# A change to a kernel

A Trainium2 kernel in raw Bass. Each change is traced through the code before it is run; then its result is given, and at the end why.

## The inputs

From the reference program:

~~~python
D_MODEL = 1024
BATCH = 1
SEQ = 512
DEPTH = 2
CHUNK = 64
MEM_LEN = 256
EPS = 1e-6
NEG_INF = -1e30
A_Q_HEADS = 8
A_KV_HEADS = 2
A_HEAD_DIM = 64
A_WINDOW = 128
A_WIN_CHUNKS = A_WINDOW // CHUNK
A_WIDTH = A_Q_HEADS * A_HEAD_DIM
B_HEADS = 4
B_KEY_DIM = 128
B_VAL_DIM = 128
B_WIDTH = B_HEADS * B_VAL_DIM
ROT_BASE = 10000.0
C_WIDTH = D_MODEL
C_CONV = 3
X_HEADS = 4
X_HEAD_DIM = D_MODEL // X_HEADS
EVEN_SPLITS = (A_WIDTH,
               A_KV_HEADS * A_HEAD_DIM,
               A_KV_HEADS * A_HEAD_DIM,
               A_WIDTH,
               B_HEADS * B_KEY_DIM,
               B_HEADS * B_KEY_DIM,
               B_WIDTH,
               B_WIDTH)
EVEN_IN = sum(EVEN_SPLITS)
EVEN_SPLIT_POINTS = tuple(int(p) for p in np.cumsum(EVEN_SPLITS)[:-1])
MIX_WIDTH = A_WIDTH + B_WIDTH
ODD_IN = 4 * C_WIDTH
N_EVEN = (DEPTH + 1) // 2
N_ODD = DEPTH // 2
DEPTH_2 = 1
POOL_WINDOWS = (2, 4, 8, 16)
POOL_GROUPS = 4
POOL_GROUP_DIM = D_MODEL // 8
MLA_HEADS = 8
def setup_inputs(seed=0):
    out = dict(first_inputs(seed))
    for name, value in second_inputs(seed + 1).items():
        if name != "x":
            out[name + "_2"] = value
    return out
def setup_inputs(seed=0):
    import zlib
    import numpy as np
    out = dict(_drawn_inputs(seed))
    spreads = {}
    factors = {'e_norm': 3.01,
     'e_sink': 64.0,
     'o_norm': 2.917,
     'o_conv_b': 3.846,
     'c_norm': 8.0,
     'c_mem_norm': 8.0,
     'gate_b_2': 6.28,
     'q_norm_g_2': 5.214,
     'kv_norm_g_2': 5.827,
     'mem_norm_g_2': 8.0,
     'b_router_group_2': 64.0,
     'b_router_expert_2': 31.384,
     'pool_scale_2': 8.0,
     'ffn_norm_g_2': 4.813}
    for name, (base, spread) in spreads.items():
        noise = np.random.default_rng([zlib.crc32(name.encode()), seed]).standard_normal(out[name].shape)
        drawn = base * np.exp(spread * noise) if base else spread * noise
        out[name] = __import__('jax').numpy.asarray(drawn.astype(out[name].dtype))
    for name, factor in factors.items():
        out[name] = (out[name] * factor).astype(out[name].dtype)
    return out
~~~

## The kernel

This version passes the check below. Parts that the changes do not touch are left out, as marked.

~~~python
from contextlib import ExitStack
import numpy as np
import concourse.bass as bass
from concourse import mybir
F32 = mybir.dt.float32
F32R = mybir.dt.float32r
I32 = mybir.dt.int32
ALU = mybir.AluOpType
ACT = mybir.ActivationFunctionType
AX = mybir.AxisListType
P = 128
T = 512
TT = T // P
D = 1024
KT = D // P
MEM = 256
MT = MEM // P
# ... lines 18 to 20 left out
RING = 3
BANKS = 4
# ... lines 23 to 53 left out
UNIT0, ACC0, RELEASE = {}, {}, []
# ... lines 55 to 71 left out
def build(nc, stream, x_in, mem_in, mem2_in, vectors, tables, decay, window, causal, pool_edge, positions, ident_in,
          router_w, router_b, iota_in, slot_in, before_in, w_gu, w_dn, out):
    ctx = ExitStack()
    with ctx:
        def sb(name, shape, dt=F32):
            return ctx.enter_context(nc.sbuf_tensor(name, shape, dt))
        def sem(name):
            return ctx.enter_context(nc.semaphore(name))
        w_ring = sb("w_ring", [P, RING, D])
        hi_ring = sb("hi_ring", [P, RING, D], F32R)
        lo_ring = sb("lo_ring", [P, RING, D], F32R)
        X = sb("X", [P, KT, T])
        xa_hi = sb("xa_hi", [P, KT, T], F32R)
        xa_lo = sb("xa_lo", [P, KT, T], F32R)
        yb_hi = sb("yb_hi", [P, KT, T], F32R)
        yb_lo = sb("yb_lo", [P, KT, T], F32R)
        cm_hi = sb("cm_hi", [P, 5 * T], F32R)
        cm_lo = sb("cm_lo", [P, 5 * T], F32R)
        U = sb("U", [P, KT, T])
        arena = sb("arena", [P, 11264])
        sumsq = sb("sumsq", [P, T])
        RB = sb("RB", [P, T])
        RBm = sb("RBm", [P, MEM])
        sq = sb("sq", [P, 2, T])
        ident = sb("ident", [P, P])
        ones = sb("ones", [P, P])
# ... lines 98 to 102 left out
        eps = sb("eps", [P, 1])
# ... lines 104 to 111 left out
        G = ps("G", [P, BANKS, T])
        S = ps("S", [P, 2, T])
        TR = ps("TR", [P, T])
        O = ps("O", [P, T])
        def V(name, j):
            return vec[:, VECTORS[name][0] + j:VECTORS[name][0] + j + 1]
        def A(lo, *shape):
            n = int(np.prod(shape))
            v = arena[:, lo:lo + n]
            if len(shape) == 2:
                v = v.rearrange("p (a b) -> p a b", a=shape[0])
            return v
# ... lines 124 to 127 left out
        landed = [sem(f"unit_landed{i}") for i in range(RING)]
# ... lines 129 to 137 left out
        col_full = sem("norm_cols")
        col_root = sem("norm_root")
        diag = sem("norm_diag")
        bc_full = sem("norm_bc")
        rb_ready = sem("norm_ready")
        gate_done = sem("gate_done")
        y_ready = sem("y_ready")
        y_high = sem("y_high")
        y_low = sem("y_low")
        s_full = sem("score_full")
        s_max = sem("score_max")
        s_exp = sem("score_exp")
        s_norm = sem("score_norm")
        t_full = sem("prob_t")
        pt_ready = sem("prob_t_ready")
        o_full = sem("o_full")
        o_free = sem("o_free")
        dve_order = sem("dve_order")
        sd_ready = sem("decayed_ready")
        sd_full = sem("decay_scores")
        rsq = sem("ret_square")
# ... lines 159 to 165 stand in the diff
        edge_land = sem("edge_landed")
        pos_land = sem("positions_landed")
        consts = sem("consts")
# ... lines 169 to 216 left out
        YB = {}
# ... lines 218 to 221 left out
        YL = {}
# ... lines 223 to 231 left out
        GB = {}
# ... lines 233 to 240 left out
        bv = A(4096, 4, T)
        swaP, swaPT = A(6144, 2, T), A(7168, 2, T)
        decayT = A(1024, 4, T)
        retSD = A(6144, 4, T)
        ret_root, ret_rinv = A(3072, T), A(3584, T)
        e_gs, e_y32, e_gl = A(8192, 2, T), A(9216, 2, T), A(10240, 2, T)
        bq, bk = U[:, 0:4, :], U[:, 4:8, :]
        Umem = U[:, 0:4, :].rearrange("p a (b c) -> p (a b) c", c=MEM)
        xk, xv = A(0, KT, MEM), A(2048, 2, D)
        xP, xPT = A(4096, 2, T), [A(5120, 4, T), A(7168, 4, T)]
# ... lines 251 to 259 left out
        mP, mPT = A(8064, 2, T), A(9088, 4, T)
        qn, kn = U[:, 0:4, :], U[:, 4:8, :]
        b_gl, b_gs, b_tmp = A(8064, 2, T), A(9088, 2, T), A(10112, T)
# ... lines 263 to 271 stand in the diff
        r_t = [A(512 + 128 * i, 4, 32) for i in range(8)]
        r_s = [A(1536 + 4 * i, 4) for i in range(16)]
        gu_w = [A(4096, KT, 512), A(0, KT, 512)]
# ... lines 275 to 277 left out
        before = A(10624, P)
# ... lines 279 to 284 left out
        sel_t = [yb_hi[:, 2 + i, :] for i in range(2)]
        ys_hi = yb_hi[:, 4:6, :]
        ys_lo = yb_hi[:, 6:8, :]
# ... lines 288 to 303 stand in the diff
                    sp.wait_ge(low, r * RING + (s + 1 - RING))
                    sp.dma_start(w_ring[:, s, :],
                                 stream[bass.ds(r * RING + s, 1)].rearrange("a p n -> (a p) n")
                                 ).then_inc(landed[s], 16)
            sp.wait_ge(evac, ACC0["g_mem"] + 16)
            sp.dma_start(gu_w[0], w_gu[0]).then_inc(ex_gu[0], 16)
            sp.dma_start(dn_w[0], w_dn[0]).then_inc(ex_dn[0], 16)
            sp.wait_ge(low, UNITS_PADDED)
            sp.dma_start(dn_w[1], w_dn[1]).then_inc(ex_dn[1], 16)
            sp.wait_ge(flag, 1)
            sp.dma_start(gu_w[1], w_gu[1]).then_inc(ex_gu[1], 16)
            def pair_loads(it, r):
                for e in range(2):
                    sp.wait_ge(gu_full, it * 2 + (e - 1))
                    sp.dma_start(gu_w[e], w_gu[bass.ds(r * 2 + e, 1)].rearrange("a p k n -> (a p) k n")
                                 ).then_inc(ex_gu[e], 16)
                sp.wait_ge(dn_full, it * 2)
# ... lines 321 to 329 left out
            for f in range(KT):
                sp.wait_ge(fin, f + 1)
                sp.dma_start(out[:, f, :], U[:, f, :]).then_inc(stored, 16)
            sp.wait_ge(stored, 16 * KT)
        @block.gpsimd
        def _(pool):
            nc.gpsimd.memset(ones[:, :], 1.0).then_inc(consts, 1)
            nc.gpsimd.memset(eps[:, :], EPS).then_inc(consts, 1)
            def lows(first, last):
                with pool.Fori(first // RING, last // RING) as r:
                    for s in range(RING):
                        pool.wait_ge(high, r * RING + (s + 1))
                        nc.gpsimd.tensor_tensor(lo_ring[:, s, :], w_ring[:, s, :], hi_ring[:, s, :],
                                                ALU.subtract).then_inc(low, 1)
            lows(0, UNITS_PADDED)
# ... lines 345 to 351 stand in the diff
                    m = state["high"]
                    act.wait_ge(landed[m % RING], 16 * (m // RING + 1))
                    if m >= RING:
                        kind, value = RELEASE[m - RING]
                        act.wait_ge(full if kind == "full" else used, value)
                    nc.scalar.activation(hi_ring[:, m % RING, :], w_ring[:, m % RING, :], ACT.Copy).then_inc(high, 1)
                    state["high"] += 1
            def unit_done(name, i):
                highs_through(UNIT0[name] + i + RING)
            def norm_tile(name, f, src, gain, dst, ready):
                i, base, sbase, n, w, split = NB[name]
                act.wait_ge(*ready)
                if base + f >= 2:
                    act.wait_ge(ssq, base + f - 1)
                if f == 0 and i > 0:
                    act.wait_ge(bc_full, i)
                nc.scalar.activation(sq[:, (base + f) % 2, 0:w], src, ACT.Square).then_inc(xsq, 1)
                if split:
                    nc.scalar.activation(dst, src, ACT.Identity, scale=gain).then_inc(xhi, 1)
            def norm_root(name, width):
                i, _, _, n, w, _ = NB[name]
                act.wait_ge(col_full, i + 1)
                nc.scalar.activation(root[:, 0:w // P], O[:, 0:w // P], ACT.Sqrt, bias=eps[:, :],
                                     scale=1.0 / width).then_inc(col_root, 1)
            def exps(u, heads, width, scale, probs, sink=False):
# ... lines 377 to 379 left out
                for h in range(heads):
                    i = nc.scalar.activation(probs[:, u % 2, h * width:(h + 1) * width],
                                             S[:, u % 2, h * width:(h + 1) * width], ACT.Exp,
                                             bias=nb[:, u % 2, h:h + 1], scale=scale,
# ... lines 384 to 386 left out
                i.then_inc(s_exp, 1)
# ... lines 388 to 393 left out
            def high_of(ready, src, dst):
                act.wait_ge(*ready)
                nc.scalar.activation(dst, src, ACT.Copy).then_inc(y_high, 1)
# ... lines 397 to 405 stand in the diff
                    unit_done(name, i)
            def swa_exp(u):
                t = u % TT
                exps(u, 2, P if t == 0 else 2 * P, 64 ** -0.5, swaP, sink=True)
            def swa_copy(u):
# ... lines 411 to 437 stand in the diff
                norm_root(name, D)
            def residual(stage, norm, gain, split=True):
# ... lines 440 to 445 left out
            def cross(i, norm):
                for name, k in ((f"k{i}", 8), (f"v{i}a", 4), (f"v{i}b", 4), (f"q{i}", 8)):
                    for j in range(k):
                        unit_done(name, j)
                        if name[0] == "k" and j == 0:
                            norm_root(norm, D)
                base = SU[f"x{i}"]
# ... lines 453 to 470 stand in the diff
            norm_root("o", D)
            for f in range(KT):
# ... lines 473 to 502 left out
            for half in range(2):
                for name, k in ((f"uv{half}", 1), (f"uk{half}", 1), (f"uq{half}", 3)):
                    for j in range(k):
                        unit_done(name, j)
# ... lines 507 to 525 stand in the diff
            unit_done("pool_w", 0)
            for g in range(4):
                high_of((evac, ACC0["pool_w"] + g + 1), p_y32[:, g % 2, :], yb_hi[:, 4 + g, :])
            def branch(stage, g0, bias):
                for f in range(0, KT, 2):
                    for e in range(2):
# ... lines 532 to 541 stand in the diff
            base = SU["x2"]
# ... lines 543 to 553 stand in the diff
                        high_of((o_full, OB["x2"] + j + 1), O[:, :], yb_hi[:, j, :])
            branch("g_mem", GB["mem"], "gate_b2")
# ... lines 556 to 565 left out
            for i in range(2 * TT):
                act.wait_ge(tm_full, i + 1)
                t, c = divmod(i, 2)
                nc.scalar.activation(tok_hi[:, t, c * T:(c + 1) * T], G[:, i % BANKS, :], ACT.Copy).then_inc(tm_hi, 1)
# ... lines 570 to 575 left out
            def take_tokens(it, b):
# ... lines 577 to 580 left out
                nc.scalar.activation(sel_t[b], TR[:, :], ACT.Copy).then_inc(st_ready, 1)
            def pair(it, b, more=True):
                act.wait_ge(gu_full, it * 2 + 2)
                nc.scalar.activation(silu_g, O[:, 0:2 * P], ACT.Silu).then_inc(eh_silu, 1)
                act.wait_ge(ws_ready, it + 1)
                for c in range(2):
                    act.wait_ge(dn_full, it * 2 + (c + 1))
                    nc.scalar.activation(ys_hi[:, c, :], G[:, 2 + c, :], ACT.Copy,
                                         scale=wslot[:, b:b + 1]).then_inc(ys_h, 1)
# ... lines 590 to 608 left out
        def _(dve):
            dve.wait_ge(consts, 2)
            dve.wait_ge(boot, 80)
# ... lines 612 to 617 left out
            def do(ins):
                note(ins)
                settle()
            def norm_tile(name, f, src, gain, hi, lo):
                i, base, sbase, n, w, split = NB[name]
                if split:
                    dve.wait_ge(xhi, sbase + f + 1)
                    nc.vector.scalar_tensor_tensor(lo, src, gain, hi, ALU.mult, ALU.subtract).then_inc(xlo, 1)
                dve.wait_ge(xsq, base + f + 1)
                if f == 0:
                    if i:
                        dve.wait_ge(col_full, i)
                    nc.vector.tensor_copy(sumsq[:, 0:w], sq[:, (base + f) % 2, 0:w]).then_inc(ssq, 1)
                else:
                    dve.wait_ge(ssq, base + f)
                    nc.vector.tensor_tensor(sumsq[:, 0:w], sumsq[:, 0:w], sq[:, (base + f) % 2, 0:w],
                                            ALU.add).then_inc(ssq, 1)
            def norm_cols(name, dst):
                i, _, _, n, w, _ = NB[name]
                dve.wait_ge(col_root, i + 1)
                do(nc.vector.reciprocal(dst[:, 0:w // P], root[:, 0:w // P]))
                for t in range(w // P):
                    ins = nc.vector.tensor_scalar(sq[:, 0, t * P:(t + 1) * P], ident[:, :], dst[:, t:t + 1], None,
                                                  ALU.mult)
                    if t < w // P - 1:
                        note(ins)
                ins.then_inc(diag, 1)
            def norm_bc(name, dst):
                i, _, _, n, w, _ = NB[name]
                dve.wait_ge(bc_full, i + 1)
                nc.vector.tensor_copy(dst[:, 0:w], TR[:, 0:w]).then_inc(rb_ready, 1)
                dve.wait_ge(rb_ready, i + 1)
# ... lines 650 to 654 left out
            def scaled(a, dst, by, w=T):
                take(a)
                nc.vector.tensor_tensor(dst, G[:, a % BANKS, 0:w], by, ALU.mult).then_inc(evac, 1)
            def by_token(a, dst, col):
                take(a)
                nc.vector.tensor_scalar(dst, G[:, a % BANKS, 0:T], col, None, ALU.mult).then_inc(evac, 1)
# ... lines 661 to 701 left out
            def normalise(u, heads, width, probs, sink=False):
                dve.wait_ge(s_exp, u + 1)
# ... lines 704 to 712 left out
                ins.then_inc(s_norm, 1)
            yl = {"high": 0, "low": 0}
            def low_of(src, hi, lo, signal):
# ... lines 716 to 722 stand in the diff
            norm_end("e", rc, RB)
            note(nc.vector.tensor_tensor(cosT, cosT, RB[:, :], ALU.mult))
# ... lines 725 to 731 left out
            nc.vector.tensor_tensor(ak[64:P, 1, :], G[64:P, a % BANKS, :], RB[64:P, :], ALU.mult).then_inc(evac, 1)
# ... lines 733 to 748 left out
            def swa_max(u):
                j, t = divmod(u, TT)
# ... lines 751 to 788 stand in the diff
                norm_end(name, rcm, RBm)
            def residual(stage, norm, gain):
                for f in range(KT):
                    a = ACC0[stage] + f
                    take(a)
                    nc.vector.tensor_tensor(X[:, f, :], X[:, f, :], G[:, a % BANKS, :], ALU.add).then_inc(evac, 1)
# ... lines 795 to 799 left out
            dve.wait_ge(mem_land[0], 16)
            mem_norm("m0", Umem, "m_norm0")
            residual("e_out", "c0", "c_norm0")
            def cross(i, norm):
# ... lines 804 to 810 left out
                for j in range(KT):
                    scaled(ACC0[f"q{i}"] + j, U[:, j, :], RB[:, :])
                base = SU[f"x{i}"]
# ... lines 814 to 825 stand in the diff
            do(nc.vector.memset(c_z[:, 0:2], 0.0))
            for f in range(KT):
# ... lines 828 to 839 left out
                dve.wait_ge(gate_done, g + 1)
                nc.vector.tensor_tensor(c_y32[:, f % 2, :], c_cv, c_gs[:, g % 2, :], ALU.mult).then_inc(y_ready, 1)
                low_of(c_y32[:, f % 2, :], yb_hi[:, f, :], yb_lo[:, f, :], y_low)
            dve.wait_ge(mem_land[1], 16)
# ... lines 844 to 896 left out
            for half in range(2):
                if half:
                    dve.wait_ge(o_full, 24 + 4)
# ... lines 900 to 905 left out
                for e in range(2):
                    a = ACC0[f"uq{half}"] + 4 + 2 * e
                    take(a + 1)
                    nc.vector.tensor_tensor(sq[:, 0, :], G[:, a % BANKS, :], cosq, ALU.mult).then_inc(evac, 1)
                    do(nc.vector.tensor_tensor(sq[:, 1, :], G[:, (a + 1) % BANKS, :], sinq, ALU.mult))
                    dve.wait_ge(evac, a + 1)
                    nc.vector.tensor_tensor(qrope[:, e, :], sq[:, 0, :], sq[:, 1, :], ALU.add).then_inc(evac, 1)
                    dve.wait_ge(evac, a + 2)
# ... lines 914 to 927 stand in the diff
                scaled(a, b_gl[:, g % 2, :], RB[:, :])
                dve.wait_ge(gate_done, g + 1)
# ... lines 930 to 935 stand in the diff
            settle()
            for g in range(4):
# ... lines 938 to 950 left out
                nc.vector.tensor_tensor(y[:, 0:16], y[:, 0:16], pu[:, 16:32], ALU.subtract).then_inc(y_ready, 1)
# ... lines 952 to 958 left out
            def branch(stage, g0, last=False):
                for f in range(0, KT, 2):
# ... lines 961 to 963 left out
                    for e in range(2):
                        dve.wait_ge(gate_done, g0 + f + e + 1)
# ... lines 966 to 970 left out
                        if last:
                            ins.then_inc(y_ready, 1)
                            dve.wait_ge(y_ready, YB["merged"] + f + e + 1)
# ... lines 974 to 981 stand in the diff
                by_token(ACC0["v2"] + m, v2t[:, m, :], rcm[:, m:m + 1])
            for j in range(4):
                scaled(ACC0["xq"] + j, q2[:, j, :], RB[:, :])
            base = SU["x2"]
# ... lines 986 to 995 stand in the diff
                        low_of(O[:, :], yb_hi[:, j, :], yb_lo[:, j, :], o_free)
            branch("g_mem", GB["mem"], last=True)
# ... lines 998 to 1067 left out
            def take_tokens(it, b):
                dve.wait_ge(ws_full, it + 1)
                nc.vector.tensor_copy(wslot[0:SLOTS, b:b + 1], O[0:SLOTS, 0:1]).then_inc(ws_half, 1)
# ... lines 1071 to 1124 left out
        def _(pe):
            pe.wait_ge(consts, 2)
            pe.wait_ge(boot, 80)
            def mm(*args, **kw):
                return nc.tensor.matmul(*args, **kw)
# ... lines 1130 to 1135 left out
            def bank_free(a):
                if a >= BANKS:
                    pe.wait_ge(evac, a - BANKS + 1)
            def unit_ready(n):
                pe.wait_ge(low, n + 1)
            def tile(name, i, hi, lo, w=T, acc=None, k0=0, k=KT, part=0, ready=None):
                n = UNIT0[name] + i
                a = ACC0[name] + i if acc is None else acc
                unit_ready(n)
                bank_free(a)
                for kk in range(k):
                    if ready:
                        pe.wait_ge(*ready(kk))
                    b = part * k + kk
                    ins = three(G[:, a % BANKS, 0:w], n, slice(b * P, (b + 1) * P), hi[:, k0 + kk, 0:w],
                                lo[:, k0 + kk, 0:w], kk == 0, kk == k - 1)
                ins.then_inc(full, 1)
# ... lines 1153 to 1170 left out
            def norm_cols(name):
                i, base, _, n, w, _ = NB[name]
                pe.wait_ge(ssq, base + n)
                for t in range(w // P):
                    ins = mm(O[:, t:t + 1], sumsq[:, t * P:(t + 1) * P], ones[:, 0:1], start=True, stop=True)
                ins.then_inc(col_full, 1)
            def norm_bc(name):
                i, _, _, _, w, _ = NB[name]
                pe.wait_ge(diag, i + 1)
                mm(TR[:, 0:w], ones[:, :], sq[:, 0, 0:w], start=True, stop=True).then_inc(bc_full, 1)
            def norm(name):
                norm_cols(name)
                norm_bc(name)
# ... lines 1184 to 1186 left out
            def transposed(u, probs, blocks):
                pe.wait_ge(s_norm, u + 1)
# ... lines 1189 to 1194 left out
            def scores_free(u):
                if u >= 2:
                    pe.wait_ge(s_exp, u - 1)
# ... lines 1198 to 1218 left out
            def swa_scores(u):
                j, t = divmod(u, TT)
                scores_free(u)
                k0 = max(0, t - 1) * P
                w = P if t == 0 else 2 * P
                for h in range(2):
                    ins = mm(S[:, u % 2, h * w:(h + 1) * w], aq[:, j, t * P:(t + 1) * P], ak[:, h, k0:k0 + w],
                             start=True, stop=True)
                ins.then_inc(s_full, 1)
            def swa_values(u):
                j, t = divmod(u, TT)
                pe.wait_ge(pt_ready, u + 1)
                if t == 0 and j:
                    pe.wait_ge(y_ready, j)
# ... lines 1233 to 1237 left out
                                 swaPT[:, u % 2, b * P:(b + 1) * P], start=b == 0, stop=b == 2 * len(kts) - 1)
                if t == TT - 1:
                    ins.then_inc(o_full, 1)
# ... lines 1241 to 1282 stand in the diff
                    if j == 0:
                        norm_cols(norm_name)
                    if j == 1:
# ... lines 1286 to 1293 left out
                ob = {0: 8, 1: 16}[i]
                def scores(u):
                    hp, t = divmod(u, TT)
                    scores_free(base + u)
                    for h in range(2):
                        for d in range(2):
                            j = 2 * (2 * hp + h) + d
# ... lines 1301 to 1324 stand in the diff
            norm_cols("o")
            tile("conv", 1, xa_hi, xa_lo)
# ... lines 1327 to 1334 stand in the diff
            tile("qd", 0, xa_hi, xa_lo, ready=low_ready("mix"))
            norm_cols("mix")
            tile("qd", 1, xa_hi, xa_lo)
# ... lines 1338 to 1347 left out
            for half in range(2):
# ... lines 1349 to 1365 left out
                pe.wait_ge(evac, ACC0[f"uq{half}"] + 8)
                def scores(u):
                    h, t = divmod(u, TT)
                    hh = h % 4
                    q, w = slice(t * P, (t + 1) * P), P * (t + 1)
                    scores_free(base + u)
                    s = S[:, (base + u) % 2, 0:w]
# ... lines 1373 to 1382 stand in the diff
                        if h:
                            pe.wait_ge(o_free, 16 + h)
                        for kt in range(TT):
                            ins = mm(O[:, kt * P:T], vh[:, kt, (h % 4) * P:(h % 4 + 1) * P], mPT[:, kt, kt * P:T],
                                     start=kt == 0, stop=kt == TT - 1)
                        ins.then_inc(o_full, 1)
            for f in range(KT):
                tile("br_mla", 2 * f, xa_hi, xa_lo)
                tile("br_mla", 2 * f + 1, yb_hi, yb_lo,
# ... lines 1392 to 1397 stand in the diff
            def branch(stage, k0, ready):
                for f in range(0, KT, 2):
                    a = ACC0[stage] + 2 * f
                    for e in range(2):
                        tile(stage, f // 2 * 3 + e, xa_hi, xa_lo, acc=a + e)
# ... lines 1403 to 1409 stand in the diff
            for j in range(4):
                tile("xq", j, xa_hi, xa_lo)
            pe.wait_ge(evac, ACC0["xq"] + 4)
            pe.wait_ge(rb_ready, NB["m2"][0] + 1)
            base = SU["x2"]
            def scores2(u):
                hp, t = divmod(u, TT)
                scores_free(base + u)
                for h in range(2):
                    j = 2 * hp + h
                    ins = mm(S[:, (base + u) % 2, h * MEM:(h + 1) * MEM], q2[:, j, t * P:(t + 1) * P],
# ... lines 1421 to 1430 stand in the diff
                    for h in range(2):
                        j = 2 * hp + h
                        if j:
                            pe.wait_ge(o_free, 24 + j)
# ... lines 1435 to 1437 left out
                        ins.then_inc(o_full, 1)
# ... lines 1439 to 1448 left out
            for i in range(2 * TT):
                t, c = divmod(i, 2)
                if i >= BANKS:
                    pe.wait_ge(tm_lo, i - BANKS + 1)
# ... lines 1453 to 1537 left out
def lay_out_stream(i):
# ... lines 1539 to 1541 left out
    aq, ak, av, ag, bq, bk, bv, bg = split(i["e_w_in"][0], (512, 128, 128, 512, 512, 512, 512, 512))
# ... lines 1543 to 1566 left out
    for half in range(2):
# ... lines 1568 to 1632 left out
def kernel(**inputs):
# ... lines 1634 to 1658 left out
    args = [nc.dram_tensor(f"in_{k}_dram", v.shape, mybir.dt.from_np(v.dtype), kind="ExternalInput").ap() for k, v in arrays.items()]
# ... lines 1660 to 1668 left out
~~~

## The check

Each version is built for the chip and then run in the instruction-level simulator with its race detector on. The run must end, and the outputs must be finite and agree with the reference within bounds. A version can fail by a data race, a semaphore race, a deadlock, NaN or inf, wrong values, a read of memory that it has not written, or a refusal by the build. The simulator fills memory that was never written with NaN and refuses most reads of bytes that still belong to an earlier tile.

## Change 1, to the kernel above

~~~diff
--- before.py
+++ after.py
@@ -159,7 +159,7 @@
         rsum = sem("ret_sum")
         rroot = sem("ret_root")
         boot = sem("boot_loads")
-        x_land = sem("x_landed")
+        x_land = [sem(f"x_landed{f}") for f in range(KT)]
         mem_land = [sem(f"mem_landed{i}") for i in range(3)]
         decay_land = sem("decay_landed")
         mla_land = sem("mla_tables_landed")
@@ -263,9 +263,9 @@
         pu, pa, pb_ = A(0, T + 16), A(528, T + 16), A(1056, T + 16)
         edge = A(1600, 4, 16)
         p_y32 = A(1664, 2, T)
-        m2raw, q2 = A(0, KT, MEM), A(0, 4, T)
-        k2t, v2t = A(2048, 4, MEM), A(3072, 2, T)
-        P2, PT2 = A(4096, 2, T), [A(5120, 4, T), A(5120, 4, T)]
+        m2raw, q2 = A(2816, KT, MEM), A(2816, 4, T)
+        k2t, v2t = A(0, 4, MEM), A(1024, 2, T)
+        P2, PT2 = A(4864, 2, T), [A(5888, 4, T), A(5888, 4, T)]
         rw = A(0, KT, 36)
         r_b, r_iota = A(288, 36), A(324, 32)
         r_lg = A(356, 4, 36)
@@ -288,16 +288,24 @@
         xg = U[:, 0:2, :].rearrange("p a (b c) -> p (a b) c", c=P)
         hid = U[:, 2, :].rearrange("p (j e s) -> p j e s", j=2, e=2)
         silu_g = RB[:, 0:2 * P]
+        def ret_o(h):
+            return O[:, :] if h % 2 == 0 else TR[:, :]
+        def ret_sums(h):
+            return G[:, (ACC0["e_bg"] + h + 2) % BANKS, :]
+        def x_o(j):
+            return O[:, :] if j < 4 or j % 2 == 0 else TR[:, :]
         block = ctx.enter_context(nc.Block())
         @block.sync
         def _(sp):
             sp.dma_start(vec[:, :], vectors).then_inc(boot, 16)
+            sp.dma_start(w_ring[:, 0, :], stream[0]).then_inc(landed[0], 16)
+            for f in range(KT):
+                sp.dma_start(X[:, f, :], x_in[:, f, :]).then_inc(x_land[f], 16)
             sp.dma_start(ident[:, :], ident_in).then_inc(boot, 16)
-            sp.dma_start(X[:, :, :], x_in).then_inc(x_land, 16)
             sp.dma_start(cosT, tables[0]).then_inc(boot, 16)
             sp.dma_start(sinT, tables[1]).then_inc(boot, 16)
             sp.dma_start(RBm[:, :], window).then_inc(boot, 16)
-            for n in range(RING):
+            for n in range(1, RING):
                 sp.dma_start(w_ring[:, n, :], stream[n]).then_inc(landed[n], 16)
             with sp.Fori(1, UNITS_PADDED // RING) as r:
                 for s in range(RING):
@@ -345,7 +353,6 @@
         @block.scalar
         def _(act):
             act.wait_ge(consts, 2)
-            act.wait_ge(boot, 80)
             state = {"high": 0}
             def highs_through(n):
                 while state["high"] <= min(n, UNITS_PADDED - 1):
@@ -397,9 +404,11 @@
             def gate(acc, g, logits, result, func, bias=0.0):
                 act.wait_ge(evac, acc + 1)
                 nc.scalar.activation(result[:, g % 2, :], logits[:, g % 2, :], func, bias=bias).then_inc(gate_done, 1)
+            act.wait_ge(boot, 80)
             for f in range(KT):
-                norm_tile("e", f, X[:, f, :], V("e_norm", f), xa_hi[:, f, :], (x_land, 16))
-            highs_through(RING - 1)
+                norm_tile("e", f, X[:, f, :], V("e_norm", f), xa_hi[:, f, :], (x_land[f], 16))
+                if f % 3 == 0:
+                    highs_through(f // 3)
             norm_root("e", D)
             for name, k in (("e_aq", 4), ("e_ak", 1), ("e_bq", 4), ("e_bk", 4), ("e_av", 1), ("e_bv", 4)):
                 for i in range(k):
@@ -411,27 +420,38 @@
                 w = 256 if u % TT == 0 else 512
                 copy_t(u, swaPT[:, u % 2, 0:w], w)
             swa_exp(0)
+            swa_exp(1)
             for u in range(16):
-                if u + 1 < 16:
-                    swa_exp(u + 1)
+                j, t = divmod(u, TT)
+                if t == 0 and j:
+                    high_of((y_ready, YB["swa"] + j), e_y32[:, (j - 1) % 2, :], yb_hi[:, j - 1, :])
+                swa_copy(u)
+                if u + 2 < 16:
+                    swa_exp(u + 2)
                 if u == 14:
                     act.dma_start(decayT, decay).then_inc(decay_land, 16)
-                swa_copy(u)
-                if u % TT == TT - 1:
-                    j = u // TT
+                if t == 0:
                     unit_done("e_ag", j)
                     gate(ACC0["e_ag"] + j, GB["ag"] + j, e_gl, e_gs, ACT.Silu)
-                    high_of((y_ready, YB["swa"] + j + 1), e_y32[:, j % 2, :], yb_hi[:, j, :])
+            high_of((y_ready, YB["swa"] + 4), e_y32[:, 1, :], yb_hi[:, 3, :])
+            def ret_finish(h):
+                act.wait_ge(rsum, h + 1)
+                nc.scalar.activation(ret_root, ret_sums(h), ACT.Sqrt, bias=eps[:, :], scale=1.0 / P).then_inc(rroot, 1)
+            def ret_high(h):
+                high_of((y_ready, YB["ret"] + h + 1), e_y32[:, h % 2, :], yb_hi[:, 4 + h, :])
             for h in range(4):
+                unit_done("e_bg", h)
+                gate(ACC0["e_bg"] + h, GB["bg"] + h, e_gl, e_gs, ACT.Silu)
+                if h:
+                    ret_finish(h - 1)
                 act.wait_ge(o_full, 4 + h + 1)
                 if h == 3:
                     act.dma_start(Umem, mem_in).then_inc(mem_land[0], 16)
-                nc.scalar.activation(sq[:, 0, :], O[:, :], ACT.Square).then_inc(rsq, 1)
-                unit_done("e_bg", h)
-                gate(ACC0["e_bg"] + h, GB["bg"] + h, e_gl, e_gs, ACT.Silu)
-                act.wait_ge(rsum, h + 1)
-                nc.scalar.activation(ret_root, TR[:, :], ACT.Sqrt, bias=eps[:, :], scale=1.0 / P).then_inc(rroot, 1)
-                high_of((y_ready, YB["ret"] + h + 1), e_y32[:, h % 2, :], yb_hi[:, 4 + h, :])
+                nc.scalar.activation(sq[:, 0, :], ret_o(h), ACT.Square).then_inc(rsq, 1)
+                if h:
+                    ret_high(h - 1)
+            ret_finish(3)
+            ret_high(3)
             def mem_norm(name, raw, landed_sem, gain):
                 for f in range(KT):
                     norm_tile(name, f, raw[:, f, :], V(gain, f), mem_hi[:, f, :], (landed_sem, 16))
@@ -453,18 +473,17 @@
                 def one(u):
                     exps(base + u, 2, MEM, 256 ** -0.5, xP)
                 one(0)
+                one(1)
                 for u in range(8):
-                    if u + 1 < 8:
-                        one(u + 1)
                     hp, t = divmod(u, TT)
                     copy_t(base + u, xPT[hp][:, :, t * P:(t + 1) * P], T, True)
-                    if u == 7:
-                        pass
-                for j in range(KT):
-                    high_of((o_full, OB[f"x{i}"] + j + 1), OBANK(j), yb_hi[:, j, :])
+                    if u + 2 < 8:
+                        one(u + 2)
+                    if u >= 4:
+                        high_of((o_full, OB[f"x{i}"] + u - 3), x_o(u - 4), yb_hi[:, u - 4, :])
+                for j in range(4, KT):
+                    high_of((o_full, OB[f"x{i}"] + j + 1), x_o(j), yb_hi[:, j, :])
             OB = {"x0": 8, "x1": 16, "mla": 24, "x2": 32}
-            def OBANK(j):
-                return O[:, :]
             cross(0, "c0")
             act.dma_start(Umem, mem_in).then_inc(mem_land[1], 16)
             residual("o0", "o", "o_norm")
@@ -507,19 +526,22 @@
                 def one(u):
                     exps(base + u, 1, P * (u % TT + 1), 192 ** -0.5, mP)
                 one(16 * half)
+                one(16 * half + 1)
                 for u in range(16 * half, 16 * half + 16):
-                    if u + 1 < 16 * half + 16:
-                        one(u + 1)
                     t = u % TT
                     copy_t(base + u, mPT[:, 0:t + 1, t * P:(t + 1) * P], P * (t + 1), True)
+                    if u + 2 < 16 * half + 16:
+                        one(u + 2)
                     if t == TT - 1:
                         j = u // TT
                         high_of((o_full, OB["mla"] + j + 1), O[:, :], yb_hi[:, j, :])
             act.dma_start(edge, pool_edge).then_inc(edge_land, 16)
+            act.dma_start(m2raw, mem2_in).then_inc(mem_land[2], 16)
             for f in range(KT):
                 unit_done("br_mla", 2 * f)
                 gate(ACC0["br_mla"] + 2 * f, GB["mla"] + f, b_gl, b_gs, ACT.Sigmoid, V("gate_b1", f))
                 unit_done("br_mla", 2 * f + 1)
+            mem_norm("m2", m2raw, mem_land[2], "m2_norm")
             for g in range(4):
                 unit_done("pool", g)
                 high_of((y_ready, YB["pooled"] + g + 1), p_y32[:, g % 2, :], yb_hi[:, g, :])
@@ -532,10 +554,7 @@
                         unit_done(stage, f // 2 * 3 + e)
                         gate(ACC0[stage] + 2 * f + e, g0 + f + e, b_gl, b_gs, ACT.Sigmoid, V(bias, f + e))
                     unit_done(stage, f // 2 * 3 + 2)
-            act.wait_ge(y_low, YL["y_pool"] + 4)
-            act.dma_start(m2raw, mem2_in).then_inc(mem_land[2], 16)
             branch("g_pool", GB["pool"], "gate_b0")
-            mem_norm("m2", m2raw, mem_land[2], "m2_norm")
             for name in ("k2", "v2", "xq"):
                 for j in range(4):
                     unit_done(name, j)
@@ -543,11 +562,12 @@
             def one2(u):
                 exps(base + u, 2, MEM, P ** -0.5, P2)
             one2(0)
+            one2(1)
             for u in range(8):
-                if u + 1 < 8:
-                    one2(u + 1)
                 hp, t = divmod(u, TT)
                 copy_t(base + u, PT2[0][:, :, t * P:(t + 1) * P], T, True)
+                if u + 2 < 8:
+                    one2(u + 2)
                 if t == TT - 1:
                     for e in range(2):
                         j = 2 * hp + e
@@ -716,7 +736,6 @@
                 yl["high"] += 1
                 dve.wait_ge(y_high, yl["high"])
                 nc.vector.tensor_tensor(lo, src, hi, ALU.subtract).then_inc(signal, 1)
-            dve.wait_ge(x_land, 16)
             swa_m = RBm
             for f in range(KT):
                 norm_tile("e", f, X[:, f, :], V("e_norm", f), xa_hi[:, f, :], xa_lo[:, f, :])
@@ -751,38 +770,54 @@
                 sink = vec[:, VECTORS["sink"][0] + 2 * j:VECTORS["sink"][0] + 2 * j + 2]
                 w = P if t == 0 else 2 * P
                 maxima(u, 2, w, 64 ** -0.5, swa_m[:, 256 - w:256], 0, sink)
+            def swa_low(j):
+                low_of(e_y32[:, j % 2, :], yb_hi[:, j, :], yb_lo[:, j, :], y_low)
             swa_max(0)
+            swa_max(1)
             for u in range(16):
-                if u + 1 < 16:
-                    swa_max(u + 1)
                 j, t = divmod(u, TT)
                 normalise(u, 2, P if t == 0 else 2 * P, swaP, sink=True)
+                if u + 2 < 16:
+                    swa_max(u + 2)
+                g = GB["ag"] + j
+                if t == 0:
+                    scaled(ACC0["e_ag"] + j, e_gl[:, g % 2, :], RB[:, :])
+                    if j:
+                        swa_low(j - 1)
                 if t == TT - 1:
-                    g = GB["ag"] + j
-                    scaled(ACC0["e_ag"] + j, e_gl[:, g % 2, :], RB[:, :])
                     dve.wait_ge(gate_done, g + 1)
                     dve.wait_ge(o_full, j + 1)
                     nc.vector.tensor_tensor(e_y32[:, j % 2, :], O[:, :], e_gs[:, g % 2, :],
                                             ALU.mult).then_inc(y_ready, 1)
-                    low_of(e_y32[:, j % 2, :], yb_hi[:, j, :], yb_lo[:, j, :], y_low)
+            swa_low(3)
             dve.wait_ge(decay_land, 16)
+            def ret_y(h):
+                g = GB["bg"] + h
+                dve.wait_ge(rroot, h + 1)
+                do(nc.vector.reciprocal(ret_rinv, ret_root))
+                do(nc.vector.tensor_tensor(e_y32[:, h % 2, :], ret_o(h), ret_rinv, ALU.mult))
+                dve.wait_ge(gate_done, g + 1)
+                nc.vector.tensor_tensor(e_y32[:, h % 2, :], e_y32[:, h % 2, :], e_gs[:, g % 2, :],
+                                        ALU.mult).then_inc(y_ready, 1)
+            def ret_low(h):
+                low_of(e_y32[:, h % 2, :], yb_hi[:, 4 + h, :], yb_lo[:, 4 + h, :], y_low)
             n = 0
             for h in range(4):
+                g = GB["bg"] + h
+                scaled(ACC0["e_bg"] + h, e_gl[:, g % 2, :], RB[:, :])
                 for jt in range(TT):
                     w = T - jt * P
                     dve.wait_ge(sd_full, n + 1)
                     nc.vector.tensor_tensor(retSD[:, n % 4, 0:w], S[:, n % 2, 0:w], decayT[:, h, 0:w],
                                             ALU.mult).then_inc(sd_ready, 1)
                     n += 1
-                g = GB["bg"] + h
-                scaled(ACC0["e_bg"] + h, e_gl[:, g % 2, :], RB[:, :])
-                dve.wait_ge(rroot, h + 1)
-                do(nc.vector.reciprocal(ret_rinv, ret_root))
-                do(nc.vector.tensor_tensor(e_y32[:, h % 2, :], O[:, :], ret_rinv, ALU.mult))
-                dve.wait_ge(gate_done, g + 1)
-                nc.vector.tensor_tensor(e_y32[:, h % 2, :], e_y32[:, h % 2, :], e_gs[:, g % 2, :],
-                                        ALU.mult).then_inc(y_ready, 1)
-                low_of(e_y32[:, h % 2, :], yb_hi[:, 4 + h, :], yb_lo[:, 4 + h, :], y_low)
+                if h > 1:
+                    ret_low(h - 2)
+                if h:
+                    ret_y(h - 1)
+            ret_low(2)
+            ret_y(3)
+            ret_low(3)
             def mem_norm(name, raw, gain):
                 for f in range(KT):
                     norm_tile(name, f, raw[:, f, :], V(gain, f), mem_hi[:, f, :], mem_lo[:, f, :])
@@ -814,12 +849,15 @@
                 def top(u):
                     maxima(base + u, 2, MEM, 256 ** -0.5)
                 top(0)
+                top(1)
                 for u in range(8):
-                    if u + 1 < 8:
-                        top(u + 1)
                     normalise(base + u, 2, MEM, xP)
-                for j in range(KT):
-                    low_of(O[:, :], yb_hi[:, j, :], yb_lo[:, j, :], o_free)
+                    if u + 2 < 8:
+                        top(u + 2)
+                    if u >= 5:
+                        low_of(x_o(u - 5), yb_hi[:, u - 5, :], yb_lo[:, u - 5, :], o_free)
+                for j in range(3, KT):
+                    low_of(x_o(j), yb_hi[:, j, :], yb_lo[:, j, :], o_free)
             cross(0, "c0")
             residual("o0", "o", "o_norm")
             norm_end("o", rc, RB)
@@ -914,14 +952,17 @@
                 def top(u):
                     t = u % TT
                     maxima(base + u, 1, P * (t + 1), 192 ** -0.5, maskc, P * t)
+                def mla_low(j):
+                    low_of(O[:, :], yb_hi[:, j, :], yb_lo[:, j, :], o_free)
                 top(16 * half)
+                top(16 * half + 1)
                 for u in range(16 * half, 16 * half + 16):
-                    if u + 1 < 16 * half + 16:
-                        top(u + 1)
                     normalise(base + u, 1, P * (u % TT + 1), mP)
-                    if u % TT == TT - 1:
-                        j = u // TT
-                        low_of(O[:, :], yb_hi[:, j, :], yb_lo[:, j, :], o_free)
+                    if u + 2 < 16 * half + 16:
+                        top(u + 2)
+                    if u % TT == 1 and u > 16 * half + 1:
+                        mla_low(u // TT - 1)
+                mla_low(4 * half + 3)
             for f in range(KT):
                 g = GB["mla"] + f
                 a = ACC0["br_mla"] + 2 * f
@@ -930,6 +971,8 @@
                 take(a + 1)
                 nc.vector.tensor_tensor(U[:, f, :], G[:, (a + 1) % BANKS, :], b_gs[:, g % 2, :],
                                         ALU.mult).then_inc(evac, 1)
+            dve.wait_ge(mem_land[2], 16)
+            mem_norm("m2", m2raw, "m2_norm")
             dve.wait_ge(edge_land, 16)
             for z in (pu, pa, pb_):
                 note(nc.vector.memset(z[:, 0:16], 0.0))
@@ -974,8 +1017,6 @@
                         else:
                             do(ins)
             branch("g_pool", GB["pool"])
-            dve.wait_ge(mem_land[2], 16)
-            mem_norm("m2", m2raw, "m2_norm")
             for j in range(4):
                 scaled(ACC0["k2"] + j, k2t[:, j, :], RBm[:, :], MEM)
             for m in range(MT):
@@ -986,10 +1027,11 @@
             def top2(u):
                 maxima(base + u, 2, MEM, P ** -0.5)
             top2(0)
+            top2(1)
             for u in range(8):
-                if u + 1 < 8:
-                    top2(u + 1)
                 normalise(base + u, 2, MEM, P2)
+                if u + 2 < 8:
+                    top2(u + 2)
                 if u % TT == TT - 1:
                     for e in range(2):
                         j = u // TT * 2 + e
@@ -1241,42 +1283,55 @@
             pe.wait_ge(evac, ACC0["e_bv"] + 4)
             pe.wait_ge(rb_ready, 1)
             swa_scores(0)
+            swa_scores(1)
             for u in range(16):
-                if u + 1 < 16:
-                    swa_scores(u + 1)
+                if u % TT == 0:
+                    tile("e_ag", u // TT, xa_hi, xa_lo)
                 transposed(u, swaP, 2 if u % TT == 0 else 4)
+                if u + 2 < 16:
+                    swa_scores(u + 2)
                 swa_values(u)
-                if u % TT == TT - 1:
-                    tile("e_ag", u // TT, xa_hi, xa_lo)
-            pe.wait_ge(s_norm, 16)
-            n = 0
+            def ret_scores(m):
+                h, jt = divmod(m, TT)
+                w = T - jt * P
+                if m >= 2:
+                    pe.wait_ge(sd_ready, m - 1)
+                mm(S[:, m % 2, 0:w], bk[:, h, jt * P:(jt + 1) * P], bq[:, h, jt * P:T], start=True,
+                   stop=True).then_inc(sd_full, 1)
+            def ret_sum(h):
+                bank_free(ACC0["e_bg"] + h + 2)
+                pe.wait_ge(rsq, h + 1)
+                mm(ret_sums(h), ones[:, :], sq[:, 0, :], start=True, stop=True).then_inc(rsum, 1)
+            pe.wait_ge(s_exp, 16)
+            ret_scores(0)
+            ret_scores(1)
             for h in range(4):
-                def ret_scores(m, jt):
-                    w = T - jt * P
-                    if m >= 2:
-                        pe.wait_ge(sd_ready, m - 1)
-                    mm(S[:, m % 2, 0:w], bk[:, h, jt * P:(jt + 1) * P], bq[:, h, jt * P:T], start=True,
-                       stop=True).then_inc(sd_full, 1)
-                ret_scores(4 * h, 0)
-                if h == 0:
-                    pe.wait_ge(y_ready, 4)
-                else:
-                    pe.wait_ge(y_ready, 4 + h)
+                if h > 1:
+                    pe.wait_ge(rroot, h - 1)
+                tile("e_bg", h, xa_hi, xa_lo)
+                if h:
+                    ret_sum(h - 1)
+                pe.wait_ge(y_ready, (4, 4, 5, 6)[h])
                 for jt in range(TT):
-                    if jt + 1 < TT:
-                        ret_scores(4 * h + jt + 1, jt + 1)
-                    pe.wait_ge(sd_ready, 4 * h + jt + 1)
-                    ins = mm(O[:, jt * P:T], bv[:, jt, h * P:(h + 1) * P], retSD[:, (4 * h + jt) % 4, 0:T - jt * P],
+                    m = 4 * h + jt
+                    pe.wait_ge(sd_ready, m + 1)
+                    ins = mm(ret_o(h)[:, jt * P:T], bv[:, jt, h * P:(h + 1) * P], retSD[:, m % 4, 0:T - jt * P],
                              start=jt == 0, stop=jt == TT - 1)
-                ins.then_inc(o_full, 1)
-                tile("e_bg", h, xa_hi, xa_lo)
-                pe.wait_ge(rsq, h + 1)
-                mm(TR[:, :], ones[:, :], sq[:, 0, :], start=True, stop=True).then_inc(rsum, 1)
-            norm("m0")
-            def project(stage, hi, lo, base=None, sems=None):
+                    if jt == TT - 1:
+                        ins.then_inc(o_full, 1)
+                    if m + 2 < 16:
+                        ret_scores(m + 2)
+            ret_sum(3)
+            def project(stage, hi, lo, base=None, sems=None, beside=None):
                 for f in range(KT):
+                    if stage == "e_out" and f in (0, 1):
+                        pe.wait_ge(rroot, f + 3)
                     tile(stage, f, hi, lo, ready=(lambda kk: (sems, base + kk + 1)) if f == 0 else None)
-            project("e_out", yb_hi, yb_lo, YL["swa"], y_low)
+                    if beside and f == 2:
+                        norm_cols(beside)
+                    if beside and f == 3:
+                        norm_bc(beside)
+            project("e_out", yb_hi, yb_lo, YL["swa"], y_low, beside="m0")
             def cross(i, norm_name):
                 for j in range(KT):
                     tile(f"k{i}", j, mem_hi, mem_lo, MEM)
@@ -1301,24 +1356,25 @@
                             ins = mm(S[:, (base + u) % 2, h * MEM:(h + 1) * MEM], U[:, j, t * P:(t + 1) * P],
                                      xk[:, j, :], start=d == 0, stop=d == 1)
                     ins.then_inc(s_full, 1)
-                def values(hp):
+                def values(j):
+                    hp, h = divmod(j // 2, 2)
                     pe.wait_ge(pt_ready, base + 4 * hp + 4)
-                    for h in range(2):
-                        for d in range(2):
-                            j = 2 * (2 * hp + h) + d
-                            if j:
-                                pe.wait_ge(o_free, ob - 8 + j)
-                            for m in range(MT):
-                                ins = mm(O[:, :], xv[:, m, j * P:(j + 1) * P], xPT[hp][:, 2 * h + m, :],
-                                         start=m == 0, stop=m == MT - 1)
-                            ins.then_inc(o_full, 1)
+                    if j:
+                        pe.wait_ge(o_free, ob - 8 + (j if j < 5 else j - 1))
+                    for m in range(MT):
+                        ins = mm(x_o(j), xv[:, m, j * P:(j + 1) * P], xPT[hp][:, 2 * h + m, :],
+                                 start=m == 0, stop=m == MT - 1)
+                    ins.then_inc(o_full, 1)
                 scores(0)
+                scores(1)
                 for u in range(8):
-                    if u + 1 < 8:
-                        scores(u + 1)
                     transposed(base + u, xP, 4)
-                values(0)
-                values(1)
+                    if u + 2 < 8:
+                        scores(u + 2)
+                    if u >= 4:
+                        values(u - 4)
+                for j in range(4, KT):
+                    values(j)
             cross(0, "c0")
             project("o0", yb_hi, yb_lo, 0, o_free)
             tile("conv", 0, xa_hi, xa_lo, ready=low_ready("o"))
@@ -1327,8 +1383,7 @@
             norm_bc("o")
             for i in range(2, 32):
                 tile("conv", i, xa_hi, xa_lo)
-            norm("m1")
-            project("o_out", yb_hi, yb_lo, YL["conv"], y_low)
+            project("o_out", yb_hi, yb_lo, YL["conv"], y_low, beside="m1")
             cross(1, "c1")
             project("o1", yb_hi, yb_lo, 8, o_free)
             norm("f1")
@@ -1373,10 +1428,11 @@
                     mm(s, qn[:, hh, q], kn[:, hh, 0:w], start=True, stop=False)
                     mm(s, qrope[:, hh // 2, q], krope[:, hh % 2, 0:w], start=False, stop=True).then_inc(s_full, 1)
                 scores(16 * half)
+                scores(16 * half + 1)
                 for u in range(16 * half, 16 * half + 16):
-                    if u + 1 < 16 * half + 16:
-                        scores(u + 1)
                     transposed(base + u, mP, u % TT + 1)
+                    if u + 2 < 16 * half + 16:
+                        scores(u + 2)
                     if u % TT == TT - 1:
                         h = u // TT
                         pe.wait_ge(pt_ready, base + u + 1)
@@ -1392,6 +1448,10 @@
                      ready=(lambda kk: (o_free, 16 + kk + 1)) if f == 0 else None)
             for g in range(4):
                 tile("pool", g, xa_hi, xa_lo)
+                if g == 0:
+                    norm_cols("m2")
+                if g == 1:
+                    norm_bc("m2")
             for g in range(4):
                 tile("pool_w", 0, yb_hi, yb_lo, acc=ACC0["pool_w"] + g, k0=g, k=1, part=g,
                      ready=lambda kk: (y_low, YL["pooled"] + g + 1))
@@ -1403,7 +1463,6 @@
                     for e in range(2):
                         tile(stage, f // 2 * 3 + 2, yb_hi, yb_lo, acc=a + 2 + e, k0=k0, k=4, part=e, ready=ready)
             branch("g_pool", 4, lambda kk: (y_low, YL["y_pool"] + kk + 1))
-            norm("m2")
             for j in range(4):
                 tile("k2", j, mem_hi, mem_lo, MEM)
             wide("v2", 4, MT, mem_hi, mem_lo)
@@ -1421,10 +1480,11 @@
                              k2t[:, j, :], start=True, stop=True)
                 ins.then_inc(s_full, 1)
             scores2(0)
+            scores2(1)
             for u in range(8):
-                if u + 1 < 8:
-                    scores2(u + 1)
                 transposed(base + u, P2, 4)
+                if u + 2 < 8:
+                    scores2(u + 2)
                 hp, t = divmod(u, TT)
                 if t == TT - 1:
                     pe.wait_ge(pt_ready, base + u + 1)
~~~

### Trace

1. Hunks in order.
- `x_land` becomes eight semaphores.
- m2raw/q2, k2t/v2t, P2 and PT2 move in the arena.
- `ret_o`, `ret_sums` and `x_o` alternate O/TR and name G banks.
- SP loads w_ring slot 0 right after vec, and X in eight pieces.
- ACT's boot wait moves and the first highs interleave with the norm.
- The sliding-window loop (ACT, DVE, PE) is resequenced, with e_ag at t == 0.
- Retention is pipelined one head deep on all three engines.
- cross issues values per j.
- MLA lows are delayed.
- m2 moves before the pool, and its load moves to the end of MLA.
- m0 and m1 columns go inside `project(..., beside=...)`.

2. Start. `boot` gets vec, ident, cosT, sinT and RBm: 5 × 16 = 80, as both waits ask. Slot 0 gets one load and `range(1, RING)` covers 1 and 2, so each `landed` reaches 16. Highs come at f = 0, 3, 6 for units 0, 1, 2. DVE loses `dve.wait_ge(x_land, 16)`. Does it read X early? Its read follows `dve.wait_ge(xhi, sbase + f + 1)`, raised by ACT after `x_land[f]`. That line orders it.

3. Arena in float columns: k2t 0..1024, v2t 1024..2048, m2raw and q2 2816..4864, P2 4864..5888, PT2 5888..7936. Pool buffers reach 1584, edge 1600..1664, p_y32 1664..2688; b_gl starts at 8064. Early m2raw meets none of these. MLA tables in 2816..4864 are on left-out lines, but the DMA follows ACT's wait for the eighth MLA `o_full`, after every MLA score and value. DVE writes k2t and v2t after its own pool work; ACT's p_y32 reads are behind `y_high`, which `low_of` waits on. q2 is written by the engine that read m2raw, and ACT's reads precede `col_root`.

4. Sliding-window order. DVE was max0, max1, norm0, max2; it still is. ACT was exp0, exp1, copy0, exp2; the same. So the two-deep probs and maxima slots keep their ordering. PE now issues scores(u+2) after transposed(u), with `pe.wait_ge(s_exp, u - 1)` giving s_exp >= u+1 for that call. At u = 0: e_ag 0, transposed(0) after s_norm 1, scores(2) after s_exp 1; DVE max(2) gets s_full 3, then takes e_ag. At u = 4: ACT's high waits y_ready 1, which DVE raised at u = 3 from O after o_full 1, needing only copy(3). PE values(4) waits y_ready 1. At u = 14 ACT loads decayT; exp(15) ran at u = 13, so all 16 score sets have been seen.

5. Retention banks, with b = ACC0["e_bg"]. e_bg h is in b+h, sums in b+2, b+3, b+4, b+5 mod 4. Does e_bg 2 overwrite sum 0 in b+2? `pe.wait_ge(rroot, h - 1)` gives rroot >= 1. e_bg 3 needs 2. e_out tiles 0 and 1 take b+4 and b+5, the banks of sums 2 and 3, and wait rroot 3 and 4. `bank_free(b+h+2)` covers the gate column formerly there. Every reuse has a wait.

6. O/TR in retention: heads 0 and 2 use O, 1 and 3 use TR. PE waits y_ready 4, 4, 5, 6. Head 1's TR was last read by swa_copy(15), covered by pt_ready 16 before values. Head 2 needs ret_y(0), the fifth y; head 3 needs ret_y(1), the sixth. Those ys follow `rroot`, so the Square read is covered too.

7. Retention as a cycle? ACT at h = 1: gate 1, ret_finish(0) on rsum 1, o_full 6, Square, ret_high(0). PE at h = 1: e_bg 1, ret_sum(0) on rsq 1, values. DVE at h = 1: scaled, four decays, ret_y(0). None needs a later item. At h = 3 PE needs y_ready 6 from DVE's h = 2 pass, whose decays 8..11 use scores issued by PE within heads 1 and 2. sq[:, 0] is rewritten at Square h after rsum h. ret_root is rewritten after ret_high of the prior head, hence after DVE's reciprocal. e_y32 parity 0 is rewritten by ret_y(2), after ret_low(0) at h = 2.

8. retSD covers swaP and swaPT. DVE has already waited o_full 4, so all swa values are done. Slot n % 4 at n = 4: sd_full 5 comes from scores(4), issued after value 2, hence after value 0; the Trainium skill's TensorE page says matmuls complete in program order. S reuse waits sd_ready m-1; the first pair waits s_exp 16.

9. `beside="m0"`: ACT's norm_root waits col_full, raised after e_out 2. Are those weights ready? unit_done(e_bg, 3) converts through UNIT0 + 6, that is e_out 0, 1, 2 if that stage follows as the bank arithmetic expects. Exactly enough. Tile 3's weights come in the ACT residual (partly left out) after norm_root. Four banks are free, so PE reaches norm_bc before DVE's residual. norm_cols writes O after ssq, later than ret_y(2); norm_bc writes TR after diag, later than ret_y(3). m1 after conv has the same three-unit margin.

10. cross: x_o is O for j = 0..4 and 6, TR for 5 and 7. At u = 4 TR is still for transposes, and j = 0..3 use O. Waits: j = 4 needs 4 lows, j = 5 needs 4 plus pt_ready base+8 (last TR copy done), j = 6 needs 5 (low of j = 4), j = 7 needs 6 (low of j = 5). u = 5: PE scores(7), then values(1) on o_free 1; DVE normalise(5), top(7), low(0) on ACT's u = 4 high. No circle. Then u = 7: values(3) needs low(2), on DVE's u = 7. It drains.

11. MLA: lows come at u = 5, 9, 13, end; 21, 25, 29, end, giving j = 0..7. Values h at u = 4h+3 waits 16 + h, and low(h-1) is at 4h+1. ACT waits o_full before rewriting mPT.

12. m2 early: br_mla 15 leaves pool 0..2 converted; PE does pool 0, cols, pool 1, bc, with four free banks. O was released by o_free 24 and TR by pt_ready. mem_hi's aliases are on left-out lines; the printed reads between (xa, yb) do not use it.

13. Nothing remains open on the printed lines. The riskiest access is the retention sum in a G bank, closed by `pe.wait_ge(rroot, h - 1)` and the matching e_out wait; next is the m0 columns with its exact three-unit lead. Residual doubt lies in the left-out aliases. The forecast is a pass.

Verdict before the run: it passes the check (chance of passing: 86 in 100).

### Result

The version passed the check.

## Why change 1 passed

A near version deadlocked:

~~~text
DeadlockException: Deadlock detected!
simulate(): machine quiescent with 11 timeline(s) still parked — deadlock:
  Core 0: PL waits for ACT, ACT waits for PE, PE waits for PL.
  The program has branches, so an instruction said to be still to come may never run.
  Core 0: PL is stuck at I-232 (TensorTensor, kernel.py:350): unit_high (Sem103) is 174 and must be >= 175. ACT I-1619 (Activation, kernel.py:364) would add 1, but comes 2 instructions after I-1616, where ACT is stuck; 47 more instructions would add to it.
[cut]
~~~

From that version to this one:

~~~diff
--- before.py
+++ after.py
@@ -1449,5 +1449,8 @@
             for g in range(4):
                 tile("pool", g, xa_hi, xa_lo)
-            norm("m2")
+                if g == 0:
+                    norm_cols("m2")
+                if g == 1:
+                    norm_bc("m2")
             for g in range(4):
                 tile("pool_w", 0, yb_hi, yb_lo, acc=ACC0["pool_w"] + g, k0=g, k=1, part=g,
~~~

The easiest place to break is the early m2 norm. ACT now runs `mem_norm("m2", m2raw, mem_land[2], "m2_norm")` before its pool loop, and `norm_root` inside waits `act.wait_ge(col_full, i + 1)`.

By the code's rule, `highs_through(UNIT0[name] + i + RING)`, ACT has converted only three units past br_mla 15: pool 0, 1 and 2, if pool follows br_mla in the left-out layout. Pool 3 is converted only at `unit_done("pool", 0)`, after the norm. PE therefore must raise `col_full` without needing pool 3. `if g == 0:` / `norm_cols("m2")` does this after pool 0, and `norm_bc` follows pool 1.

The near version ran `norm("m2")` after all four pool tiles. Pool 3 waits `pe.wait_ge(low, n + 1)`, Pool's low waits for its high, and ACT waits for columns PE had not issued. The message prints this circle: Pool's I-232 needs `unit_high` 175 and has 174, while the missing increment, I-1619, comes after I-1616, where ACT is stuck. The waiting pair is likely `norm_root` on ACT and pool 3's `low` wait on PE; the message names neither. The unit awaited has index 174, likely pool 3.

The trace in hindsight. The forecast was right. Step 12 decided it: pool 0 to 2 are converted, and PE raises the columns after pool 0. Step 13 nevertheless ranked the retention bank and the m0 columns first and did not name m2.

Step 11 is false where it says "low(h-1) is at 4h+1": for h = 4 that gives u = 17, which `u > 16 * half + 1` excludes. `mla_low(4 * half + 3)` issues low(3) at the end of the first half, so the wait is still met. Step 2 miscounts in "as both waits ask": three engines wait for `boot` 80 on the printed lines, ACT, DVE and PE; the sum of 80 is right and meets all three.

Steps 5, 9 and 12 assumed left-out layout: accumulator and unit numbers following from stage to stage. Steps 3 and 12 left aliases open; the pass shows no such fault in the simulator and settles nothing about the chip.

To carry over. When a norm moves ahead of a stage whose weights the same engine converts, count the units already converted before its root wait, and check that the other engine can raise that semaphore using only those units.
